# A change to a kernel

A Trainium2 kernel in raw Bass. Each change is traced through the code before it is run; then its result is given, and at the end why.

## The inputs

From the reference program:

~~~python
D_MODEL = 1024
BATCH = 1
SEQ = 128
DEPTH = 2
DEC_BATCH = 1
DEC_SEQ = 256
PAST_LEN = 128
GRID_W = 64
EPS = 1e-6
ROPE_BASE = 10000.0
N_EVEN = (DEPTH + 1) // 2
N_ODD = DEPTH // 2
DA_HEADS = 4
DA_DIM = 64
DA_WIDTH = DA_HEADS * 2 * DA_DIM
Q_BLOCK = 128
GLA_HEADS = 4
GLA_DK = 64
GLA_DV = 128
GLA_WIDTH = GLA_HEADS * GLA_DV
GLA_GATE_RANK = 16
GLA_TAU = 16.0
GLA_CHUNK = 64
MIX_WIDTH = DA_WIDTH + GLA_WIDTH
IN0_WIDTHS = (2 * DA_HEADS * DA_DIM, 2 * DA_HEADS * DA_DIM, DA_HEADS * 2 * DA_DIM,
              GLA_HEADS * GLA_DK, GLA_HEADS * GLA_DK, GLA_HEADS * GLA_DV, GLA_HEADS * GLA_DV,
              2 * GLA_GATE_RANK)
IN0_WIDTH = sum(IN0_WIDTHS)
S5_GROUP_CH = 16
S5_GROUPS = D_MODEL // S5_GROUP_CH
S5_P = 64
PEER_HEADS = 8
PEER_NKEYS = 128
PEER_N = PEER_NKEYS * PEER_NKEYS
PEER_QDIM = 256
PEER_TOPK = 16
PEER_TOKEN_BLOCK = 128
kernel_name = "hybrid_diffusion_prefix_step"
F32 = jnp.float32
~~~

The reference program's inputs, by name, type and shape:

~~~text
x_prompt: float32 [1, 128, 1024]
x_sample: float32 [1, 256, 1024]
cache_da_k: float32 [1, 1, 128, 8, 64]
cache_da_v: float32 [1, 1, 128, 4, 128]
state_gla: float32 [1, 1, 2, 4, 64, 128]
state_s5: float32 [1, 1, 2, 64, 64, 2]
c: float32 [1, 1024]
c_ctx: float32 [1024]
ada_w: float32 [2, 1024, 6144]
ada_b: float32 [2, 6144]
norm_g: float32 [2, 2, 1024]
final_norm_g: float32 [1024]
mix0_w_in: float32 [1, 1024, 3104]
mix0_w_out: float32 [1, 1024, 1024]
da_lam: float32 [1, 4, 64]
da_subln_g: float32 [1, 128]
gla_gate_up: float32 [1, 2, 16, 256]
gla_gate_bias: float32 [1, 2, 256]
gla_norm_g: float32 [1, 128]
s5_w_in: float32 [1, 1024, 1024]
s5_a_re: float32 [1, 2, 64, 64]
s5_a_im: float32 [1, 2, 64, 64]
s5_log_dt: float32 [1, 2, 64]
s5_b_re: float32 [1, 2, 64, 64, 16]
s5_b_im: float32 [1, 2, 64, 64, 16]
s5_c_re: float32 [1, 2, 64, 16, 64]
s5_c_im: float32 [1, 2, 64, 16, 64]
s5_d: float32 [1, 1024]
s5_w_out: float32 [1, 1024, 2048]
peer_w_query: float32 [2, 1024, 2048]
peer_sub_keys: float32 [2, 8, 2, 128, 128]
peer_u: float32 [2, 16384, 1024]
peer_v: float32 [2, 16384, 1024]
~~~

## The kernel

This version passes the check below. Parts that the changes do not touch are left out, as marked.

~~~python
import math
from contextlib import ExitStack
import numpy as np
import concourse.bass as bass
from concourse import mybir
from concourse.alu_op_type import AluOpType as ALU
ACT = mybir.ActivationFunctionType
F32 = mybir.dt.float32
F32R = mybir.dt.float32r
F16 = mybir.dt.float16
I32 = mybir.dt.int32
U32 = mybir.dt.uint32
X_AXIS = mybir.AxisListType.X
P = 128
D = 1024
KC = D // P
T = 384
TP = 128
NT = T // P
# ... lines 20 to 23 left out
NCH = T // CHUNK
PH = 8
TOPK = 16
NKEYS = 128
# ... lines 28 to 30 left out
EARLY_MODS = 2 * KC
# ... lines 32 to 40 left out
def constants():
# ... lines 42 to 61 left out
    row = (pos // 64).astype(np.float32)[:, None] * inv
# ... lines 63 to 67 left out
class Stage:
    def __init__(self, nc, sems, name):
        self.nc, self.sems, self.name, self.mem = nc, sems, name, ExitStack()
# ... lines 71 to 74 left out
    def sb(self, name, shape, dt=F32):
        return self.mem.enter_context(self.nc.sbuf_tensor(f"{self.name}_{name}", shape, dt))
    def ps(self, name, shape):
        return self.mem.enter_context(self.nc.psum_tensor(f"{self.name}_{name}", shape, F32))
    def sem(self, name):
        return self.sems.new(f"{self.name}_{name}")
class Semaphores:
    def __init__(self, nc):
        self.nc, self.taken = nc, []
# ... lines 84 to 90 left out
class Steps:
    def __init__(self, eng, sem, base=0):
        self.eng, self.sem, self.base, self.n = eng, sem, base, 0
# ... lines 94 to 105 left out
def modulation(nc, sems, cx, d, sp5, y, first):
    NW = 3
    N = EARLY_MODS // 4
    with Stage(nc, sems, "mod") as s:
        w = s.sb("w", [P, NW, KC, 512])
        bias, cond, sg, row = s.sb("bias", [P, EARLY_MODS]), s.sb("cond", [P, KC, 2]), s.sb("sg", [P, KC, 2]), s.sb("row", [P, NW, 512])
# ... lines 112 to 115 left out
        small, loaded = s.sem("small"), [s.sem(f"w{i}_loaded") for i in range(NW)]
        sig, silu, final = s.sem("sigmoid"), s.sem("silu"), s.sem("final_g_loaded")
        xloaded, squared, added, meant, rooted = (s.sem(x) for x in ("x_loaded", "squared", "squares_added", "meant", "rooted"))
        summed, copied, turned, stored = s.sem("summed"), s.sem("copied"), s.sem("turned"), s.sem("stored")
        own, cleared = s.sem("dve"), s.sem("rows_cleared")
        with nc.Block() as block:
            @block.sync
            def _(sp):
                sp.dma_start(cond[:], d["cond"]).then_inc(small, 16)
                sp.dma_start(sp5.raw[:], d["s5_par"]).then_inc(sp5.loaded, 16)
                sp.dma_start(sp5.h0[:], d["state_s5"]).then_inc(sp5.loaded, 16)
                sp.dma_start(cx.const[:], d["consts"][:, 0:C_KEEP]).then_inc(small, 16)
                sp.dma_start(bias[:], d["ada_b"][:, 0, 0:EARLY_MODS]).then_inc(small, 16)
                sp.dma_start(normg[:], d["norm_g"][:, 0]).then_inc(small, 16)
# ... lines 130 to 141 left out
            def _(pe):
                def turn(i):
                    pe.wait_ge(copied, i + 1)
                    if i >= NW:
                        pe.wait_ge(stored, i - NW + 1)
# ... lines 147 to 164 left out
            def _(act):
                act.wait_ge(cleared, 1)
                act.wait_ge(small, 64)
                nc.scalar.activation(sg[:], cond[:], ACT.Sigmoid).then_inc(sig, 1)
                sp5.curves(act)
                for i in range(N):
# ... lines 171 to 173 left out
                    nc.scalar.activation(row[0:2, i % NW], acc[0:2, i % NW, :], ACT.Copy).then_inc(copied, 1)
# ... lines 175 to 184 left out
            def _(dve):
                st = Steps(dve, own)
                nc.vector.memset(row[:], 0.0).then_inc(cleared, 1)
                st.done(nc.vector.memset(cx.ones[:], 1.0))
                st.done(nc.vector.memset(cx.eps[:], EPS))
                dve.wait_ge(small, 64)
# ... lines 191 to 195 left out
                def columns(i):
                    dve.wait_ge(turned, i + 1)
                    nc.vector.tensor_tensor(cx.modT[:, 4 * i:4 * i + 4, :],
                                            tr[:, i % NW].rearrange("p (b c) -> p b c", b=4)[:, :, 0:2],
                                            bias[:, 4 * i:4 * i + 4].unsqueeze(2).to_broadcast([P, 4, 2]), ALU.add).then_inc(stored, 1)
# ... lines 201 to 226 left out
                dve.wait_ge(stored, N)
# ... lines 228 to 230 left out
class First:
    N, SPLIT = 3, 2
    def __init__(self, nc, s, raw, tiles):
        self.nc, self.raw, self.tiles = nc, raw, tiles
        self.hi, self.lo = s.sb("hi", [P, self.SPLIT, KC, P]), s.sb("lo", [P, self.SPLIT, KC, P])
        self.loaded, self.high, self.split = [s.sem(f"w{i}_loaded") for i in range(self.N)], s.sem("high"), s.sem("split")
    def load(self, sp, i):
        sp.dma_start(self.raw[i], self.tiles[i]).then_inc(self.loaded[i], 16)
# ... lines 239 to 244 left out
class S5Tables:
    KEPT = KC * 5 * 8 * 8 + KC * 8 + 4 * 64
    ROT = 2 * 64 * 32
    def __init__(self, s, rotations):
        n = self.KEPT + (self.ROT if rotations else 0)
        self.all = s.sb("tab", [P, n])[:]
        self.at = 0
        self.wt = self.take(KC * 3 * QP * CH, "p (q r g s) -> p q r g s", q=KC, r=3, g=QP)
        self.vt = self.take(KC * 2 * QP * CH, "p (q r g s) -> p q r g s", q=KC, r=2, g=QP)
        self.mag8 = self.take(KC * QP, "p (q g) -> p q g", q=KC)
        self.z0 = self.take(2 * NPD, "p (r n) -> p r n", r=2)
        self.last = self.take(2 * NPD, "p (r n) -> p r n", r=2)
        self.stored = s.sem("tab_stored")
        if rotations:
            self.E = self.take(self.ROT, "p (r n m) -> p r n m", r=2, n=NPD)
# ... lines 260 to 263 left out
class S5Chain:
    TWO_PI_HI, TWO_PI_LO = 6.28125, 2 * math.pi - 6.28125
    ROUND = 1.5 * 2.0 ** 23
    def __init__(self, nc, s, tab):
        self.nc, self.tab = nc, tab
        self.raw, self.h0 = s.sb("raw", [P, 3, NPD]), s.sb("h0", [P, 2, NPD])
        self.dt, self.th, self.kk, self.r, self.s2, self.sn = (s.sb(n, [P, NPD]) for n in ("dt", "th", "kk", "r", "s2", "sn"))
        self.lr, self.li, self.den, self.t1, self.t2, self.mag, self.magc, self.inv = (
            s.sb(n, [P, NPD]) for n in ("lr", "li", "den", "t1", "t2", "mag", "magc", "inv"))
        self.rot, self.coef, self.r8 = s.sb("rot", [P, 2, NPD]), s.sb("coef", [P, 2, NPD]), s.sb("r8", [P, 2, 2, NPD])
        self.LP = s.sb("LP", [P, 2, NPD, 2 * MID + 2])
        self.ta, self.tb = s.sb("ta", [P, NPD * CS // 2]), s.sb("tb", [P, NPD * CS // 2])
        self.loaded, self.curved, self.asked, self.made = (s.sem(f"s5_{x}") for x in ("loaded", "curves", "asked", "made"))
        self.own, self.n, self.cur = s.sem("s5_dve"), 0, 0
# ... lines 278 to 280 left out
    def curves(self, act):
# ... lines 282 to 288 left out
        nc.scalar.activation(self.tab.mag8.rearrange("p q d -> p (q d)"), self.t2[:], ACT.Exp, scale=float(CH)).then_inc(self.curved, 1)
# ... lines 290 to 309 left out
    def small(self):
# ... lines 311 to 361 left out
    def rotations(self, dve, m, end):
        E, r8 = self.tab.E, self.r8
        both = lambda a: (a[:, 0], a[:, 1])
        while m < end:
# ... lines 366 to 369 left out
            part = tuple(a[:, 0:NPD * m].rearrange("p (n m) -> p n m", m=m) for a in (self.ta, self.tb))
# ... lines 371 to 400 left out
    def inner(self, dve, dr):
# ... lines 402 to 407 left out
        part = tuple(a[:, 0:NPD * CH // 2].rearrange("p (q j m) -> p q j m", q=KC, m=CH) for a in (self.ta, self.tb))
# ... lines 409 to 416 left out
def norm(nc, sems, cx, name, hi, lo, layer=0, which=0, m=None, gate=None, final=None):
    with Stage(nc, sems, name) as s:
        sq, root, rstd, h = s.sb("sq", [P, KC, T]), s.sb("root", [P, T]), s.sb("rstd", [P, T]), s.sb("h", [P, KC, T])
        ss = s.ps("ss", [P, T])
        ready, squared, summed, rooted, own, stored = (s.sem(x) for x in ("x_ready", "squared", "summed", "rooted", "dve", "stored"))
        with nc.Block() as block:
# ... lines 423 to 429 left out
            def _(act):
                for k in range(KC):
                    act.wait_ge(ready, k + 1)
# ... lines 433 to 436 left out
            def _(dve):
                st = Steps(dve, own)
                if m is None:
                    dve.sem_inc(ready, KC)
                else:
                    for k in range(KC):
# ... lines 443 to 447 left out
                        ins.then_inc(ready, 1)
# ... lines 449 to 451 left out
                dve.wait_ge(ready, KC)
                st.done(nc.vector.tensor_tensor(h[:], cx.x[:], rstd[:].unsqueeze(1).to_broadcast([P, KC, T]), ALU.mult))
                st.settle()
                for k in range(KC):
                    if final is not None:
                        nc.vector.tensor_scalar(h[:, k], h[:, k], cx.finalg[:, k:k + 1], None, ALU.mult).then_inc(stored, 1)
# ... lines 458 to 466 left out
            if final is not None:
                @block.sync
                def _(sp):
                    sp.wait_ge(stored, KC)
                    sp.dma_start(final, h[:]).then_inc(ready, 16)
                    sp.wait_ge(ready, KC + 16)
class Norm:
    def __init__(self, nc, s, cx, hi, lo, layer, which, sq, h, root, rstd):
        self.nc, self.cx, self.hi, self.lo, self.layer, self.which = nc, cx, hi, lo, layer, which
        self.sq, self.h, self.root, self.rstd = sq, h, root, rstd
        self.squared, self.summed, self.rooted, self.inverted = (s.sem(f"n_{x}") for x in ("squared", "summed", "rooted", "inverted"))
        self.scaled, self.shifted, self.high, self.ready = (s.sem(f"n_{x}") for x in ("scaled", "shifted", "high", "ready"))
# ... lines 479 to 503 left out
    def lows(self, dve):
        nc, cx = self.nc, self.cx
        for k in range(KC + 2):
# ... lines 507 to 511 left out
            if k >= 2:
                dve.wait_ge(self.high, k - 1)
                lo_part(nc, self.lo[:, k - 2], self.h[:, k - 2], self.hi[:, k - 2]).then_inc(self.ready, 1)
    def scales(self, dve):
# ... lines 516 to 519 left out
        for k in range(KC + 2):
            if k < KC:
                nc.vector.tensor_tensor(self.sq[:, k], cx.x[:, k], self.rstd, ALU.mult).then_inc(self.scaled, 1)
            if k >= 2:
                dve.wait_ge(self.high, k - 1)
                lo_part(nc, self.lo[:, k - 2], self.h[:, k - 2], self.hi[:, k - 2]).then_inc(self.ready, 1)
class Rows:
    AHEAD = 2
    def __init__(self, nc, s, cx, d, first, n, at, silu, ring, used):
        self.nc, self.cx, self.d, self.first, self.n, self.at = nc, cx, d, first, n, at
        self.silu, self.ring, self.spare = silu, ring, used
        self.filled, self.used = s.sem("silu_loaded"), s.sem("row_used")
        self.loaded = [s.sem(f"row{b}_loaded") for b in range(self.AHEAD)]
    def begin(self, sp, kept=True):
        sp.dma_start(self.silu, self.d["silu" if kept else "cond_rows"]).then_inc(self.filled, 16)
    def load(self, sp, i):
        if i >= self.AHEAD:
            sp.wait_ge(self.used, i - self.AHEAD + 1)
        sp.dma_start(self.ring[:, i % self.AHEAD], self.d["ada_rows"][self.first + i]).then_inc(self.loaded[i % self.AHEAD], 16)
# ... lines 539 to 549 left out
def mix_input(nc, sems, cx, d, w_dram, hi, lo, y, v, tab, chain, first):
    NW = 3
    NY, NV = 18, 8
    N, WITH = NY + NV, 2 * KC
    with Stage(nc, sems, "in0") as s:
# ... lines 555 to 560 left out
        with Stage(nc, sems, "row") as x:
            silu, ring, spare, vt = x.sb("silu", [P, 2, D]), x.sb("ring", [P, Rows.AHEAD, D]), x.sb("spare", [P, D]), x.sb("vt", [P, 2, T])
            x.sb("rest", [P, 2 * KC * T - 5 * D - 2 * T])
        loaded = [s.sem(f"w{i}_loaded") for i in range(NW)]
# ... lines 565 to 567 left out
        nm = Norm(nc, s, cx, hi, lo, 0, 0, y, h, None, None)
# ... lines 569 to 571 left out
        with nc.Block() as block:
            @block.sync
            def _(sp):
                for i in range(First.N, N):
# ... lines 576 to 578 left out
                    if i == NW + 2:
                        sp.wait_ge(nm.ready, KC)
# ... lines 581 to 586 left out
                    if i == 12:
                        sp.dma_start(cx.const0[:], d["consts"][:, C_KEEP:C_ALL]).then_inc(tables, 16)
                        sp.wait_ge(chain.made, 1)
                        sp.dma_start(d["s5_tab"], tab.all).then_inc(tab.stored, 16)
# ... lines 591 to 595 left out
                sp.wait_ge(tab.stored, 16)
                sp.wait_ge(tables, 16)
            @block.tensor
            def _(pe):
                def product(i):
                    u = i % NW
                    if i < First.SPLIT:
                        pe.wait_ge(first.split, i + 1)
# ... lines 604 to 608 left out
                    for k in range(KC):
                        if i == 0:
                            pe.wait_ge(nm.ready, k + 1)
# ... lines 612 to 628 left out
            def _(act):
                def high_part(i):
# ... lines 631 to 634 left out
                    else:
                        act.wait_ge(first.loaded[i], 16)
# ... lines 637 to 643 left out
                for i in range(N):
# ... lines 645 to 647 left out
                    else:
                        out = vt[:, (i - NY) % 2]
                        if i == NY:
                            act.wait_ge(nm.ready, KC)
# ... lines 652 to 692 left out
class Ahead:
    SIZE = 3 * 2 * KC * P + 2 * T
    RING = 3
    def __init__(self, nc, sems, layer):
        self.nc, self.layer = nc, layer
        with Stage(nc, sems, f"pq{layer}") as s:
            self.ur, self.uh, self.ul = (s.sb(x, [P, 2, KC, P]) for x in ("ur", "uh", "ul"))
            self.sum, self.last = s.sb("sum", [P, T]), s.sb("last", [P, T])
            self.loaded = [s.sem(f"q{b}_loaded") for b in range(2)]
            self.high, self.low, self.squared, self.added = (s.sem(f"q_{x}") for x in ("high", "low", "squared", "added"))
    def load(self, sp, d, b):
        src = d["w_query"][self.layer, b:b + 1]
        sp.dma_start(self.ur[:, b], src.rearrange("a p k m -> p (a k) m")).then_inc(self.loaded[b], 16)
# ... lines 706 to 722 left out
def mix_output(nc, sems, cx, d, hi, lo, first, ahead):
    NW, N = 4, KC
    with Stage(nc, sems, "out0") as s:
        s.sb("first", [P, 2 * First.SPLIT * KC * P])
# ... lines 727 to 732 left out
        loaded = [s.sem(f"w{i}_loaded") for i in range(NW)]
        high, split, summed, updated = (s.sem(x) for x in ("high", "split", "summed", "x_updated"))
        small, own = s.sem("small_loaded"), s.sem("dve")
# ... lines 736 to 738 left out
        with nc.Block() as block:
            @block.sync
            def _(sp):
                def load(i):
                    if i >= NW + First.N:
                        sp.wait_ge(split, i - NW - First.SPLIT + 1)
                    sp.dma_start(w[:, i % NW], d["w_out0"][i]).then_inc(loaded[i % NW], 16)
                load(First.N)
                rows.begin(sp)
                sp.dma_start(bias[:], d["ada_b"][:, 0, EARLY_MODS:EARLY_MODS + IN_ROWS + OUT_ROWS]).then_inc(small, 16)
                sp.dma_start(normg[:], d["norm_g"][:, 1]).then_inc(small, 16)
# ... lines 750 to 761 left out
            def _(dve):
# ... lines 763 to 779 left out
                dve.wait_ge(small, 32)
# ... lines 781 to 800 left out
            def _(pe):
                for i in range(N):
                    u = i % NW
                    if i < First.SPLIT:
                        pe.wait_ge(first.split, i + 1)
# ... lines 806 to 816 left out
            def _(act):
                def high_part(i):
                    u = i % NW
                    if i < First.N:
                        act.wait_ge(first.loaded[i], 16)
# ... lines 822 to 838 left out
def scan_output(nc, sems, cx, d, scanned, hi, lo, fin, ahead):
    NW, N = 4, 2 * KC
    with Stage(nc, sems, "out1") as s:
# ... lines 842 to 844 left out
        loaded = [s.sem(f"w{i}_loaded") for i in range(NW)]
        high, split, summed, updated = (s.sem(x) for x in ("high", "split", "summed", "x_updated"))
        gelud, ghigh, ready, sig, gated, kept = (s.sem(x) for x in ("gelu", "gelu_high", "inputs_ready", "sigmoid", "gated", "states_stored"))
        with nc.Block() as block:
# ... lines 849 to 860 left out
            def _(dve):
# ... lines 862 to 875 left out
                for k in range(KC):
# ... lines 877 to 879 left out
                    lo_part(nc, lo[:, k], g[:, k], hi[:, k]).then_inc(ready, 1)
# ... lines 881 to 894 left out
            def _(pe):
                for i in range(N):
# ... lines 897 to 904 left out
                    for k in range(KC):
                        if i == 0:
                            pe.wait_ge(ready, k + 1)
# ... lines 908 to 960 left out
def attention(nc, sems, cx, d, y, v, o, cache):
# ... lines 962 to 965 left out
    with Stage(nc, sems, "att") as s:
# ... lines 967 to 969 left out
        mx, nm, den, rd, rl = (s.sb(n, [P, 2, 2]) for n in ("mx", "nm", "den", "rd", "rl"))
# ... lines 971 to 973 left out
        loaded, out = cache.attention, s.sem("k_v_stored")
# ... lines 975 to 978 left out
        with nc.Block() as block:
# ... lines 980 to 1032 left out
            def _(dve):
# ... lines 1034 to 1043 left out
                def maxima(i):
# ... lines 1045 to 1049 left out
                    nc.vector.tensor_scalar(nm[:, i % 2], mx[:, i % 2], -SC, None, ALU.mult).then_inc(maxed, 1)
# ... lines 1051 to 1095 left out
class Caches:
    def __init__(self, s):
        self.ck, self.cv = s.sb("ck", [P, HEADS, P]), s.sb("cv", [P, 512])
        self.lp = s.sb("lp", [P, 4, 64])
        self.gu, self.gb, self.s0 = s.sb("gu", [16, 2, 256]), s.sb("gb", [P, 4]), s.sb("s0", [P, 4, P])
        self.ga, self.gg = s.sb("ga", [P, 1]), s.sb("gg", [P, 1])
        self.attention, self.gla = s.sem("att_loaded"), s.sem("gla_loaded")
    def load(self, sp, d):
        sp.dma_start(self.lp[:], d["da_lam"]).then_inc(self.attention, 16)
        sp.dma_start(self.ck[:], d["cache_k"]).then_inc(self.attention, 16)
        sp.dma_start(self.cv[:], d["cache_v"]).then_inc(self.attention, 16)
        sp.dma_start(self.gu[:], d["gate_up"]).then_inc(self.gla, 16)
        sp.dma_start(self.gb[:], d["gate_bias"]).then_inc(self.gla, 16)
        sp.dma_start(self.s0[:], d["state_gla"]).then_inc(self.gla, 16)
        sp.dma_start(self.ga[:], d["subln_g"]).then_inc(self.gla, 16)
        sp.dma_start(self.gg[:], d["gla_g"]).then_inc(self.gla, 16)
def gla(nc, sems, cx, d, y, v, oa, o, hi, lo, cache, first):
    QG, KG, LOW_ = 8, 10, 16
    X = 4
    FA, FG = 1.0 - (0.8 - 0.6 * math.exp(-0.3 * 0)), 1.0
    r = y[:, 12:16]
    with Stage(nc, sems, "gla") as s:
# ... lines 1118 to 1135 left out
        scored, masked, outed, ocopied, stored = (s.sem(x) for x in ("scored", "masked", "o_done", "o_copied", "stored"))
# ... lines 1137 to 1143 left out
        with nc.Block() as block:
            @block.sync
            def _(sp):
# ... lines 1147 to 1149 left out
                sp.dma_start(d["new_gla"], sf[:]).then_inc(stored, 16)
                sp.wait_ge(stored, 16)
# ... lines 1152 to 1243 left out
            def _(dve):
# ... lines 1245 to 1276 left out
                bc = b[:].rearrange("p x (c i) -> p x c i", c=NCH)
# ... lines 1278 to 1366 left out
            def _(act):
# ... lines 1368 to 1400 left out
                for k in range(HEADS):
                    high_part(k, oa[:, k])
                    if k == 1:
                        act.wait_ge(keyed, 1)
                        for i in range(First.SPLIT):
                            first.high_part(act, i)
# ... lines 1407 to 1416 left out
TH = NT * PH
NB = NKEYS
CT = 8
HALF = P // 2
LOW = 10
# ... lines 1422 to 1430 stand in the diff
class Plan:
    def __init__(self, fetched, groups, held, each, values, whole, deal):
        self.fetched = self.first = fetched
        self.folded = fetched == HALF
        self.tokens = T - fetched
        self.tiles = range(fetched // P, NT)
        self.chunks, self.parts = self.tokens // CT, self.tokens // HALF
        self.held, self.each, self.values = held, each, values
        self.stored = self.parts - held
        self.odd_stored = (self.parts + 1) // 2 - held
        self.spans = [range(sum(groups[:g]), sum(groups[:g + 1])) for g in range(len(groups))]
        assert self.spans[-1].stop == self.chunks
        self.last = GATED + len(groups)
        self.ring = self.last + TAIL
        self.whole_from = NB - self.ring if whole else NB
        self.fetches = [[] for _ in range(self.last + NB)]
        first = 0
        for a, b, n in deal:
            for i in range(n):
                self.fetches[self.last + a + i * (b - a) // n].append(first + i)
            first += n
# ... lines 1452 to 1458 stand in the diff
        self.plan, self.n = plan, n
    def place(self, ahead=0):
        return (self.n + ahead) % self.plan.ring
    def has(self, ahead):
        return self.n + ahead < NB
    def whole(self, ahead=0):
        return self.n + ahead >= self.plan.whole_from
# ... lines 1466 to 1500 stand in the diff
        v, (u, o) = self.nc.vector, divmod(i, self.OPS)
        q, kind, dr = u // 4, u // 2 % 2, u % 2
        b, n = q % 2, QP * CH
        half = slice(dr * QUAD, (dr + 1) * QUAD)
        shape = [P, QUAD, CH, GC]
        steps = lambda a: a.rearrange("p g (s c) -> p g s c", c=GC)
        chans = lambda k: self.bc[:, b, 2 * kind + k, half].unsqueeze(2).to_broadcast(shape)
        tables = lambda k: self.tab[:, b, (3 * kind + k) * n:(3 * kind + k + 1) * n].rearrange("p (g s) -> p g s", g=QP)[:, half].unsqueeze(3).to_broadcast(shape)
        re, im, part = steps(self.out[:, u % 2, 0]), steps(self.out[:, u % 2, 1]), steps(self.part[:])
        if o == 0:
# ... lines 1511 to 1517 stand in the diff
                dve.wait_ge(self.built, self.OPS * u)
            ins = v.tensor_tensor(part, chans(1), tables(1 if kind else 2), ALU.mult)
        if o == 2:
            dve.wait_ge(self.built, self.OPS * u + 2)
            ins = v.tensor_tensor(re, re, part, ALU.add)
        if o == 3:
            ins = v.tensor_tensor(im, chans(0), tables(1), ALU.mult)
        if o == 4:
            dve.wait_ge(self.built, self.OPS * u + 3)
            ins = v.tensor_tensor(part, chans(1), tables(0), ALU.mult)
        if o == 5:
            dve.wait_ge(self.built, self.OPS * u + 5)
            ins = v.tensor_tensor(im, im, part, ALU.subtract if kind else ALU.add)
        ins.then_inc(self.built, 1)
def peer(nc, sems, cx, d, layer, ahead):
    plan = PLANS[layer]
    with Stage(nc, sems, f"peer{layer}") as s:
# ... lines 1535 to 1537 left out
        s.sb("rest", [P, 2 * KC * T - D])
# ... lines 1539 to 1543 left out
class Fetch:
    def __init__(self, s, plan, layer):
        self.RING = RING_ROWS[layer]
        self.layer, self.n = layer, 2 * plan.fetched
        self.h, self.rows, odd = s.sb("fh", [P, D]), s.sb("frow", [P, self.RING, D]), s.sb("fsum", [P, D])
        self.sums = self.h[:], odd[:]
        self.index = s.sb("fidx", [P, P], U32)
        self.gate, self.act, self.weight = (s.sb(x, [P, P]) for x in ("fgate", "fact", "fw"))
        self.turned, self.copied, self.indexed, self.gated, self.moved, self.shared = (
            s.sem(f"f_{x}") for x in ("h_turned", "h_copied", "indexed", "gates", "index_moved", "gates_moved"))
        self.loaded = [s.sem(f"f_row{b}_loaded") for b in range(self.RING)]
        self.used, self.curved = s.sem("f_used"), s.sem("f_gelu")
def mix_experts(nc, s, cx, d, layer, plan, hi, lo, acc, total, ahead):
# ... lines 1557 to 1559 left out
    FROM, TOKENS, EACH, VALUES = plan.first, plan.tokens, plan.each, plan.values
    held = plan.stored * HALF
# ... lines 1562 to 1564 left out
    nm = Norm(nc, s, cx, hi, lo, layer, 1, piece[:, 0:KC], piece[:, KC:2 * KC], piece[:, 2 * KC], piece[:, 2 * KC + 1])
# ... lines 1566 to 1569 left out
    with Stage(nc, s.sems, f"ret{layer}") as x:
# ... lines 1571 to 1576 left out
        posd, bd, row = x.sb("posd", [P, T, 2], F16), x.sb("bd", [P, T, 2], F16), x.sb("row", [P, T], F16)
# ... lines 1578 to 1583 left out
        stg = x.sb("stg", [P, 2, NKEYS, HALF])
        o1, oh, ol = (x.sb(k, [P, 2, CT, P], F16) for k in ("o1", "oh", "ol"))
    with Stage(nc, s.sems, f"val{layer}") as x:
        vr, vh, vl = (x.sb(k, [P, 2, D]) for k in ("vr", "vh", "vl"))
        gr = x.sb("gr", [P, 2, plan.stored, EACH * HALF])
# ... lines 1589 to 1595 stand in the diff
        pair = x.sb("w", [P, 2, 2 * TOKENS])
        spare_vr = x.sb("more_vr", [P, VALUES - 2, D]) if VALUES > 2 else None
    edge = HALF if plan.folded else 0
    def loaded_value(n):
        return vr[:, n % VALUES] if n % VALUES < 2 else spare_vr[:, n % VALUES - 2]
    wh, wl = pair[:, :, edge:edge + TOKENS], pair[:, :, TOKENS:2 * TOKENS]
    bank = s.ps("s", [P, 2, 512])
    if layer == 0:
        silu_loaded, late_loaded, row_used = s.sem("silu_loaded"), s.sem("late_loaded"), s.sem("row_used")
        row_loaded = [s.sem(f"row{b}_loaded") for b in range(ROWS_AHEAD)]
# ... lines 1606 to 1615 left out
        s.sem(x) for x in ("gates_applied", "v_high", "v_low", "w_high", "w_low", "valued"))
    gates_dram = d["gates"]
    with nc.Block() as block:
        @block.sync
        def _(sp):
# ... lines 1621 to 1626 left out
            def gate(m):
                src = gates_dram[0:plan.stored, :, m * EACH:(m + 1) * EACH, :]
# ... lines 1629 to 1637 left out
            sp.wait_ge(nm.ready, KC)
# ... lines 1639 to 1660 left out
            def slot(z):
# ... lines 1662 to 1668 left out
                if z.has(2):
                    if (z.n + 1) % EACH == 0 and z.n + 1 + EACH < NB:
# ... lines 1671 to 1674 left out
                if layer == 0:
                    if z.n == ROWS_FROM - ROWS_AHEAD:
# ... lines 1677 to 1680 left out
                    for row in (r for r in range(LATE_MODS) if row_slot(r) - ROWS_AHEAD == z.n):
                        if row >= ROWS_AHEAD:
                            sp.wait_ge(row_used, row - ROWS_AHEAD + 1)
                        sp.dma_start(mrow[:, row % ROWS_AHEAD], d["ada_rows"][IN_ROWS + OUT_ROWS + row]).then_inc(row_loaded[row % ROWS_AHEAD], 16)
                    builds.transfers(sp, z.n)
            for n in range(NB):
# ... lines 1687 to 1693 stand in the diff
                pe.wait_ge(drained, m + 1)
                a = 0 if m < J else FROM
                o = bank[:, b, 0:T - a]
                for k in range(KC):
# ... lines 1698 to 1703 left out
                    if first:
                        pe.wait_ge(nm.ready, k + 1)
# ... lines 1706 to 1733 left out
            mm.then_inc(nm.summed, 1)
            pe.wait_ge(keys_loaded, 16)
            for j in range(J):
# ... lines 1737 to 1739 left out
                if j == 1 and plan.fetched:
                    pe.wait_ge(nm.shifted, KC)
# ... lines 1742 to 1803 left out
        def _(act):
            copy = ACT.Copy
            def high(m, b, turn, sem=uhigh):
                act.wait_ge(uload[b], turn * 16 + 16)
                act.wait_ge(scored, m + 1)
                if sem is uhigh:
# ... lines 1810 to 1828 left out
            def gates(c):
                part, at = c * CT // HALF, c * CT % HALF
                half = plan.half(part)
                if at == 0 and part >= 2:
                    if half == 0:
                        act.wait_ge(gst0, part // 2 * 16 * PIECES)
                    else:
                        act.wait_ge(gst1, part // 2 * 16)
                        act.wait_ge(gst2, part // 2 * 16 * (PIECES - 1))
# ... lines 1838 to 1844 left out
            def store_piece(c, part, k):
# ... lines 1846 to 1848 left out
                if half == 0 and k < PIECES:
                    act.dma_start(gates_dram[part][:, keys], stg[:, 0, keys]).then_inc(gst0, 16)
                elif half == 1 and k == 0:
                    act.dma_start(gates_dram[part][:, keys], stg[:, 1, keys]).then_inc(gst1, 16)
                elif half == 1 and k < PIECES:
                    act.dma_start(gates_dram[part][:, keys], stg[:, 1, keys]).then_inc(gst2, 16)
            def store_rest(part, a, b):
                act.dma_start(gates_dram[part][:, a:b], stg[:, 1, a:b]).then_inc(gst2, 16)
# ... lines 1857 to 1954 left out
        def _(dve):
            st = Steps(dve, own)
            v = nc.vector
            def best(j, half):
                x = sc if half == 0 else sc2
                for t in range(NT):
                    row = x[:, j, t] if half == 0 else x[:, j % 2, t]
                    ins = st.done(v.max(v16[:, t * PH + j // 2, j % 2, 8 * half:8 * half + 8], row))
                return st.n
            def find(j, half):
                for t in range(NT):
                    row = sc[:, j, t] if half == 0 else sc2[:, j % 2, t]
# ... lines 1967 to 1974 left out
            for j in range(J):
                dve.wait_ge(kcopied, j + 1)
                first = best(j, 0)
# ... lines 1978 to 1980 left out
                dve.wait_ge(own, first)
# ... lines 1982 to 2025 left out
            def at_least(x, a):
                row = table(a).rearrange("p (a b) -> p a b", b=2).unsqueeze(1).to_broadcast(pairs)
# ... lines 2028 to 2090 left out
            def fetched(i):
                b, k = i % ft.RING, i % plan.fetched
                row = ft.rows[:, b]
                dve.wait_ge(ft.loaded[b], 16 * (i // ft.RING + 1))
                if i < plan.fetched:
                    v.scalar_tensor_tensor(row, row, 1.0, ft.h[:], ALU.mult, ALU.mult, accum_out=ft.act[:, k:k + 1]).then_inc(ft.used, 1)
# ... lines 2097 to 2107 left out
                if k < 2:
                    v.tensor_scalar(out, row, w, None, ALU.mult).then_inc(ft.used, 1)
                else:
                    dve.wait_ge(ft.used, i - 1)
                    v.scalar_tensor_tensor(out, row, w, out, ALU.mult, ALU.add).then_inc(ft.used, 1)
# ... lines 2113 to 2161 left out
            v.memset(acc[:, 2 * plan.tiles[0]:], 0.0)
# ... lines 2163 to 2169 left out
            def modulate(row, cs):
                dve.wait_ge(row_loaded[row % ROWS_AHEAD], row // ROWS_AHEAD * 16 + 16)
                if row:
                    dve.wait_ge(row_used, row)
                else:
                    dve.wait_ge(silu_loaded, 16)
                for c in cs:
                    out = mrow[:, row % ROWS_AHEAD] if c else spare[:]
                    ins = v.scalar_tensor_tensor(out, mrow[:, row % ROWS_AHEAD], 1.0, silu[:, c], ALU.mult, ALU.mult,
                                                 accum_out=cx.modT[:, 2 * MODS - LATE_MODS + row, c:c + 1])
                if c:
                    ins.then_inc(row_used, 1)
# ... lines 2182 to 2189 left out
                st.settle()
                for h in range(2):
                    st.done(v.tensor_tensor(cx.scale[:, 1, h], one[:, h], normg[:, h].unsqueeze(2).to_broadcast([P, KC, 2]), ALU.mult))
            def slot(z):
                if z.has(1):
# ... lines 2195 to 2201 stand in the diff
                    if layer == 0:
                        builds.operations(dve, z.n)
                    if not z.whole(1):
                        value_low(z, 1)
# ... lines 2206 to 2208 left out
            for n in range(NB):
# ... lines 2210 to 2212 left out
            if plan.fetched:
                dve.wait_ge(ft.used, ft.n)
                dve.wait_ge(scored, J + NB + 2)
                st.done(v.tensor_tensor(total[:], ft.sums[0], ft.sums[1], ALU.add))
                st.settle()
def add_experts(nc, sems, cx, name, layer, plan, acc, total):
    dense = 2 * plan.tiles[0]
# ... lines 2220 to 2255 left out
CH = 8
GC = P // CH
MID = 4
NPAIR = 32
NPD = 2 * NPAIR
QUAD = 4
QP = 2 * QUAD
CP, CS = TP // CH, (T - TP) // CH
# ... lines 2264 to 2267 left out
def s5_input(nc, sems, cx, d, u, y, par):
    NW = 2
    with Stage(nc, sems, "in1") as s:
# ... lines 2271 to 2274 left out
        uq, U = s.sb("uq", [P, 2, CH, CP + CS]), s.sb("U", [CP + CS, 2, QP, CH, GC])
        acc, ss = s.ps("acc", [P, NW, 512]), s.ps("ss", [P, T])
        pa, pb = s.ps("pa", [P, 2, 512]), s.ps("pb", [P, 2, 512])
        loaded = [s.sem(f"w{i}_loaded") for i in range(NW)]
        masked, split, summed, copied = (s.sem(x) for x in ("masked", "split", "summed", "copied"))
# ... lines 2280 to 2285 stand in the diff
            return (slice(at, at + m), slice(0, m), 1) if dr == 0 else (slice(at + n + 1 - m, at + n + 1), slice(0, m), -1)
        def pre_parts(dr, at, n):
            return (slice(at + 1, at + n + 1), slice(0, n), 1) if dr == 0 else (slice(at, at + n), slice(0, n), -1)
        with nc.Block() as block:
            @block.sync
            def _(sp):
                for i in range(NW):
                    sp.dma_start(w[:, i], d["s5_w_in"][i]).then_inc(loaded[i], 16)
                sp.dma_start(E[:].rearrange("p r n m -> p (r n m)"), d["s5_tab"][:, S5Tables.KEPT:]).then_inc(tabled, 16)
# ... lines 2295 to 2304 stand in the diff
                    pe.wait_ge(split, i + 1)
                    if i >= NW:
                        pe.wait_ge(copied, i - NW + 1)
                    o = acc[:, i % NW, 0:T]
                    for k in range(KC):
                        if i == 0:
                            pe.wait_ge(nm.ready, k + 1)
# ... lines 2312 to 2315 left out
                def turn(q):
# ... lines 2317 to 2319 left out
                    for st_ in range(CH):
                        mm = pe.matmul(pa[0:CP + CS, st_ // 4, (st_ % 4) * P:(st_ % 4 + 1) * P], uq[:, q % 2, st_], cx.ident, start=True, stop=True)
                    mm.then_inc(ut, 1)
                def chunk(q):
# ... lines 2324 to 2326 left out
                    for g in range(QP):
# ... lines 2328 to 2330 left out
                nm.sums(pe, ss[:])
# ... lines 2332 to 2339 left out
            def _(act):
                def group(q):
# ... lines 2342 to 2344 left out
                    for h_ in range(2):
                        src = pa[0:CP + CS, h_, :].rearrange("k (s g c) -> k s g c", s=CH // 2, g=QP)
                        ins = nc.scalar.activation(U[:, q % 2, :, h_ * CH // 2:(h_ + 1) * CH // 2, :].rearrange("k g s c -> k s g c"), src, ACT.Copy)
# ... lines 2348 to 2354 left out
                nm.squares(act)
                nm.shifts(act, ss[:])
                for i in range(KC + 2):
# ... lines 2358 to 2362 left out
                    if i < KC:
# ... lines 2364 to 2366 left out
                        nc.scalar.activation(uq[:, i % 2], u[:, i].rearrange("p (k s) -> p s k", s=CH), ACT.Copy).then_inc(uqc, 1)
# ... lines 2368 to 2370 left out
            def _(dve):
# ... lines 2372 to 2379 left out
                def before(dr):
                    for at, n in SEQS:
                        to, fr, way = pre_parts(dr, at, n)
                        for ri in range(2):
                            m8 = par.mag8[:, :, dr * QUAD:(dr + 1) * QUAD].unsqueeze(3).to_broadcast([P, KC, QUAD, n])
# ... lines 2385 to 2390 left out
                for i in range(NW):
                    parts(i)
                for c in (0, CP + 1, SLOTS):
                    v.memset(par.uc[:, :, c:c + 1], 0.0)
                for dr, a, b, c in ((0, 0, CP + 1, SLOTS - 1), (1, CP, SLOTS - 1, CP + 1)):
# ... lines 2396 to 2414 stand in the diff
    NQ, NSTATES = KC, 14
    with Stage(nc, sems, "s5") as s:
        W, V = s.sb("W", [P, 2, 2, QP, P]), s.sb("V", [P, 2, 2, QP, P])
        wa = s.sb("wa", [P, QP, P])
        WT = s.sb("WT", [P, 2, QP, P])
        MS = s.sb("MS", [P, QP, P])
        uq, ma = s.sb("uq", [P, 2, QP, SLOTS + 1]), s.sb("ma", [P, 2, 2, QUAD, SLOTS])
        W2 = QUAD * SLOTS
# ... lines 2423 to 2425 left out
        Y, SF = s.sb("Y", [ROWS, CH, QP, GC]), s.sb("SF", [P, 2, NPD])
        tp, big, X, yp = (s.ps(n, [P, 2, 512]) for n in ("tp", "big", "X", "yp"))
# ... lines 2428 to 2433 left out
        def rot(tab, n, k):
            return tab[:, bass.ds(n, 1), k].rearrange("p a (d j) n -> p (a d) (j n)", d=2)
# ... lines 2436 to 2441 left out
        with nc.Block() as block:
            @block.sync
            def _(sp):
                def load(n, b, kind, to, sem):
                    for dr in range(2):
                        src = d["s5_wv"][bass.ds(n * 4 + (2 * kind + dr), 1)]
                        sp.dma_start(to[:, b, :, dr * QUAD:(dr + 1) * QUAD, :].rearrange("p r g m -> p r (g m)"),
                                     src.rearrange("a p r g m -> p (a r) (g m)")).then_inc(sem[b], 16)
                for b in range(2):
                    load(b, b, 0, W, wload)
                    load(b, b, 1, V, vload)
                with sp.Fori(1, NQ // 2) as i:
                    for b in range(2):
                        sp.wait_ge(product, i * 4 + (2 * b - 2))
                        load(i * 2 + b, b, 0, W, wload)
# ... lines 2457 to 2543 left out
            def _(act):
                def inputs(n, b):
                    nc.scalar.activation(uq[:, b], par.uc[:, bass.ds(n * QP, QP), :], ACT.Copy).then_inc(uqd, 1)
# ... lines 2547 to 2555 left out
                def turn_copies(n):
                    for rnd in range(4):
                        act.wait_ge(turned, n * 4 + rnd + 1)
                        ri, dr = rnd // 2, rnd % 2
                        nc.scalar.activation(WT[:, ri, dr * QUAD:(dr + 1) * QUAD, :].rearrange("p j m -> p (j m)"), tp[:, rnd % 2, :], ACT.Copy).then_inc(wtc, 1)
# ... lines 2561 to 2651 left out
class S5Parameters:
    def __init__(self, s):
        self.dskip, self.masks = s.sb("dskip", [P, KC]), s.sb("masks", [P, 2, P])
        self.tab = S5Tables(s, rotations=False)
        self.wt, self.vt, self.mag8, self.z0, self.last = self.tab.wt, self.tab.vt, self.tab.mag8, self.tab.z0, self.tab.last
        self.pre, self.post = s.sb("pre", [P, KC, 2, QP, SLOTS]), s.sb("post", [P, KC, 2, QP, SLOTS])
        self.uc = s.sb("uc", [P, 2 * NPAIR, SLOTS + 1])
def build(nc, d):
# ... lines 2660 to 2664 left out
    with Stage(nc, sems, "g") as g:
# ... lines 2666 to 2671 left out
        with Stage(nc, sems, "l0") as s:
# ... lines 2673 to 2676 left out
            with Stage(nc, sems, "s5t") as s2, Stage(nc, sems, "fw") as s3:
                tab = S5Tables(s2, rotations=True)
                chain, first = S5Chain(nc, s2, tab), First(nc, s3, [v[:, i].rearrange("p h (k c) -> p (h k) c", c=P) for i in range(NT)], d["w_in0"])
                modulation(nc, sems, cx, d, chain, y, first)
                mix_input(nc, sems, cx, d, d["w_in0"], hi, lo, y, v, tab, chain, first)
            with Stage(nc, sems, "o0") as s2:
# ... lines 2683 to 2685 left out
                with Stage(nc, sems, "fo") as s3:
                    raw = y[:, 0:KC].rearrange("p k t -> p (k t)").rearrange("p (i k c) -> p i k c", i=First.N, c=P)
                    first = First(nc, s3, [raw[:, i] for i in range(First.N)], d["w_out0"])
                gla(nc, sems, cx, d, y, v, oa, og, hi, lo, cache, first)
                mix_output(nc, sems, cx, d, hi, lo, first, ahead)
# ... lines 2691 to 2715 left out
def layouts(i):
# ... lines 2717 to 2746 left out
    bc = [i["s5_b_re"][0], i["s5_b_im"][0], i["s5_c_re"][0].transpose(0, 1, 3, 2), i["s5_c_im"][0].transpose(0, 1, 3, 2)]
    bc = np.stack([by_pair(a).reshape(P, KC, QP, GC) for a in bc], 2)
    d["s5_bc"] = np.ascontiguousarray(bc.transpose(1, 0, 2, 3, 4))
    step = np.arange(P) // GC
# ... lines 2751 to 2760 left out
def kernel(**inputs):
    import concourse.bacc as bacc
    from concourse.bass_utils import run_bass_kernel_spmd
    nc = bacc.Bacc("TRN2", target_bir_lowering=False, num_devices=1)
    arrays = layouts({k: np.asarray(v) for k, v in inputs.items()})
    d = {k: nc.dram_tensor(f"in_{k}", a.shape, F32, kind="ExternalInput").ap() for k, a in arrays.items()}
# ... lines 2767 to 2773 stand in the diff
    r = run_bass_kernel_spmd(nc, [{f"in_{k}": a for k, a in arrays.items()}], core_ids=[0]).results[0]
    y = r["out_y"].transpose(2, 1, 0).reshape(T, D)
    s5 = r["out_new_s5"].reshape(2, 64, 2, KC, 2, QUAD)
    return (
# ... lines 2778 to 2783 left out
~~~

## The check

Each version is built for the chip and then run in the instruction-level simulator with its race detector on. The run must end, and the outputs must be finite and agree with the reference within bounds. A version can fail by a data race, a semaphore race, a deadlock, NaN or inf, wrong values, a read of memory that it has not written, or a refusal by the build. The simulator fills memory that was never written with NaN and refuses most reads of bytes that still belong to an earlier tile.

## Change 1, to the kernel above

~~~diff
--- before.py
+++ after.py
@@ -1422,9 +1422,10 @@
 FIRST, HOLD, TAIL = 16, 2, 4
 GATED = FIRST + HOLD
 ROWS_AHEAD = 2
-ROWS_FROM = 6
+ROWS_FROM, ROWS_WHOLE = 6, 78
 def row_slot(row):
-    return ROWS_FROM + 2 * row
+    halves = (ROWS_WHOLE - ROWS_FROM) // 2
+    return ROWS_FROM + 2 * row if row < halves else ROWS_WHOLE + row - halves
 SOON = 32
 REST = (NKEYS - SOON) // 2
 PIECES = NKEYS // SOON
@@ -1452,7 +1453,7 @@
         assert first == 2 * fetched
     def half(self, part):
         return (part + self.parts) % 2
-PLANS = (Plan(64, [3] * 12 + [2] * 2, 0, 1, 2, False, ((0, 8, 20), (8, 92, 92), (92, NB, 16))),
+PLANS = (Plan(64, [3] * 12 + [2] * 2, 0, 1, 2, False, ((0, 8, 16), (8, 92, 88), (92, NB, 24))),
          Plan(128, [2] * 16, 1, 4, 4, True, ((0, NB, 256),)))
 class Slot:
     def __init__(self, plan, n):
@@ -1466,35 +1467,44 @@
     def turn(self, ahead):
         return (self.n + ahead) // 2
 class Builds:
-    UNITS, OPS = 4 * KC, 6
+    OPS, IN_SLOTS = 6, 6
     FROM, EACH = ROWS_FROM + 2, 2
     SIZE = 2 * 4 * 8 * 16 + 2 * 5 * 8 * 8 + 2 * 2 * 4 * P + 4 * P
-    def __init__(self, nc, s, d):
-        self.nc, self.d = nc, d
-        self.bc = s.sb("bc", [P, 2, 4, QP, GC])
-        self.tab = s.sb("tab", [P, 2, 5 * QP * CH])
-        self.out, self.part = s.sb("out", [P, 2, 2, QUAD, P]), s.sb("part", [P, QUAD, P])
+    def __init__(self, nc, s, d, first, tiles, memory=None):
+        self.nc, self.d, self.first, self.tiles, self.units = nc, d, first, tiles, 4 * tiles
+        if memory is None:
+            self.bc = s.sb("bc", [P, 2, 4, QP, GC])
+            self.tab = s.sb("tab", [P, 2, 5 * QP * CH])
+            self.out, self.part = s.sb("out", [P, 2, 2, QUAD, P]), s.sb("part", [P, QUAD, P])
+        else:
+            big, small = (a.rearrange("p k t -> p (k t)") for a in memory)
+            self.out = big[:, 0:4 * QUAD * P].rearrange("p (b r g c) -> p b r g c", b=2, r=2, g=QUAD)
+            self.bc = big[:, 4 * QUAD * P:4 * QUAD * P + 8 * QP * GC].rearrange("p (b x g c) -> p b x g c", b=2, x=4, g=QP)
+            self.tab = small[:, 0:10 * QP * CH].rearrange("p (b n) -> p b n", b=2)
+            self.part = small[:, 10 * QP * CH:10 * QP * CH + QUAD * P].rearrange("p (g c) -> p g c", g=QUAD)
         self.loaded = [s.sem(f"bc{b}_loaded") for b in range(2)]
-        self.built, self.stored = s.sem("builds"), s.sem("builds_stored")
+        self.built, self.stored = s.sem("builds"), [s.sem(f"builds_stored{b}") for b in range(2)]
     def slot_of(self, op):
         return self.FROM + op // self.EACH
     def load(self, sp, q):
-        b, n = q % 2, QP * CH
+        b, n, g = q % 2, QP * CH, self.first + q
         if q >= 2:
             sp.wait_ge(self.built, 4 * self.OPS * (q - 1))
-        sp.dma_start(self.bc[:, b], self.d["s5_bc"][q]).then_inc(self.loaded[b], 16)
-        sp.dma_start(self.tab[:, b, 0:3 * n], self.d["s5_tab"][:, q * 3 * n:(q + 1) * 3 * n]).then_inc(self.loaded[b], 16)
-        sp.dma_start(self.tab[:, b, 3 * n:5 * n], self.d["s5_tab"][:, 3 * KC * n + q * 2 * n:3 * KC * n + (q + 1) * 2 * n]).then_inc(self.loaded[b], 16)
+        sp.dma_start(self.bc[:, b], self.d["s5_bc"][self.first + q]).then_inc(self.loaded[b], 16)
+        sp.dma_start(self.tab[:, b, 0:3 * n], self.d["s5_tab"][:, g * 3 * n:(g + 1) * 3 * n]).then_inc(self.loaded[b], 16)
+        sp.dma_start(self.tab[:, b, 3 * n:5 * n], self.d["s5_tab"][:, 3 * KC * n + g * 2 * n:3 * KC * n + (g + 1) * 2 * n]).then_inc(self.loaded[b], 16)
     def transfers(self, sp, n):
-        for q in range(KC):
+        for q in range(self.tiles):
             if n == (ROWS_FROM - 2 if q < 2 else self.slot_of(4 * self.OPS * (q - 1) - 1) + 1):
                 self.load(sp, q)
-        for u in range(self.UNITS):
+        for u in range(self.units):
             if n == self.slot_of(self.OPS * (u + 1) - 1) + 1:
-                sp.wait_ge(self.built, self.OPS * (u + 1))
-                sp.dma_start(self.d["s5_wv"][u], self.out[:, u % 2]).then_inc(self.stored, 16)
+                self.store(sp, u)
+    def store(self, sp, u):
+        sp.wait_ge(self.built, self.OPS * (u + 1))
+        sp.dma_start(self.d["s5_wv"][4 * self.first + u], self.out[:, u % 2]).then_inc(self.stored[u % 2], 16)
     def operations(self, dve, n):
-        for i in range(self.UNITS * self.OPS):
+        for i in range(self.units * self.OPS):
             if self.slot_of(i) == n:
                 self.operation(dve, i)
     def operation(self, dve, i):
@@ -1511,7 +1521,7 @@
             if u % 4 == 0:
                 dve.wait_ge(self.loaded[b], 48 * (q // 2 + 1))
             if u >= 2:
-                dve.wait_ge(self.stored, 16 * (u - 1))
+                dve.wait_ge(self.stored[u % 2], 16 * (u // 2))
             ins = v.tensor_tensor(re, chans(0), tables(0), ALU.mult)
         if o == 1:
             if u:
@@ -1589,7 +1599,7 @@
         if layer == 0:
             silu, mrow, spare = x.sb("silu", [P, 2, D]), x.sb("mrow", [P, ROWS_AHEAD, D]), x.sb("spare", [P, D])
             bias, normg, one = x.sb("bias", [P, LATE_MODS]), x.sb("normg", [P, 2, KC]), x.sb("one", [P, 2, KC, 2])
-            builds = Builds(nc, x, d)
+            builds = Builds(nc, x, d, 0, Builds.IN_SLOTS)
             x.sb("kept", [P, 2 * NKEYS * HALF - 6 * D - 2 * TOKENS - (3 + ROWS_AHEAD) * D - LATE_MODS - 6 * KC - Builds.SIZE])
         else:
             x.sb("kept", [P, 2 * NKEYS * HALF - 6 * D - 2 * plan.stored * EACH * HALF])
@@ -1687,7 +1697,8 @@
                 slot(Slot(plan, n))
             sp.wait_ge(xback, 16)
             if layer == 0:
-                sp.wait_ge(builds.stored, 16 * Builds.UNITS)
+                for stored in builds.stored:
+                    sp.wait_ge(stored, 16 * (builds.units // 2))
         @block.tensor
         def _(pe):
             def product(m, b, low, base, whole=False, first=False):
@@ -2195,7 +2206,10 @@
                     apply(z, 1)
                     if layer == 0:
                         for row in range(LATE_MODS):
-                            if row_slot(row) in (z.n, z.n - 1):
+                            if row_slot(row) >= ROWS_WHOLE:
+                                if row_slot(row) == z.n:
+                                    modulate(row, (0, 1))
+                            elif row_slot(row) in (z.n, z.n - 1):
                                 modulate(row, (z.n - row_slot(row),))
                         if z.n == row_slot(LATE_MODS - 1) + 2:
                             modulated()
@@ -2280,6 +2294,8 @@
         tabled, kept = s.sem("rotations_loaded"), s.sem("kept_loaded")
         uqc, ut, uu, ub, ucd = (s.sem(n) for n in ("u_ordered", "u_turned", "u_grouped", "u_chunked", "uc_copied"))
         nm = Norm(nc, s, cx, hi, lo, 1, 0, y, h, root[:], rstd[:])
+        rest = Builds(nc, s, d, Builds.IN_SLOTS, KC - Builds.IN_SLOTS, (y, h[:]))
+        BESIDE = 5
         quads = lambda a: a.rearrange("p (q d j) n -> p q d j n", d=2, j=QUAD)
         def post_parts(dr, at, n):
             m = min(n + 1, CS)
@@ -2295,10 +2311,22 @@
                 sp.dma_start(par.tab.all, d["s5_tab"][:, 0:S5Tables.KEPT]).then_inc(kept, 16)
                 sp.dma_start(par.dskip[:], d["s5_d"]).then_inc(kept, 16)
                 sp.dma_start(par.masks[:], d["s5_masks"]).then_inc(kept, 16)
+                stored = 0
                 for i in range(NW, KC):
                     sp.wait_ge(split, i - NW + 1)
                     sp.dma_start(w[:, i % NW], d["s5_w_in"][i]).then_inc(loaded[i % NW], 16)
+                    if i == NW:
+                        sp.wait_ge(nm.ready, KC)
+                        for q in range(rest.tiles):
+                            rest.load(sp, q)
+                    while rest.OPS * (stored + 1) <= BESIDE * (i - 2 * NW + 1):
+                        rest.store(sp, stored)
+                        stored += 1
+                for u in range(stored, rest.units):
+                    rest.store(sp, u)
                 sp.wait_ge(kept, 48)
+                for b in range(2):
+                    sp.wait_ge(rest.stored[b], 16 * (rest.units // 2))
             @block.tensor
             def _(pe):
                 def product(i):
@@ -2396,19 +2424,29 @@
                     for e in (a, b):
                         v.memset(quads4(par.pre[:].rearrange("p q r g n -> p (q r) g n"), dr)[:, :, :, e:e + 1], 0.0)
                     v.memset(quads4(par.post[:].rearrange("p q r g n -> p (q r) g n"), dr)[:, :, :, c:c + 1], 0.0)
+                def beside(i):
+                    for o in range(BESIDE * (i - NW), BESIDE * (i - NW + 1)):
+                        rest.operation(dve, o)
                 nm.scales(dve)
                 parts(2)
+                beside(2)
                 dve.wait_ge(tabled, 16)
                 dve.wait_ge(kept, 48)
                 parts(3)
                 before(0)
+                beside(3)
                 parts(4)
                 before(1)
+                beside(4)
                 parts(5)
                 behind(0)
+                beside(5)
                 parts(6)
                 behind(1)
+                beside(6)
                 parts(7)
+                for o in range(BESIDE * (KC - NW - 1), rest.units * rest.OPS):
+                    rest.operation(dve, o)
 def quads4(a, dr):
     return a[:, :, dr * QUAD:(dr + 1) * QUAD, :]
 def s5_scan(nc, sems, cx, d, u, par, y, fin):
@@ -2767,7 +2805,7 @@
     d.update({k: nc.dram_tensor(f"out_{k}", s, F32, kind="ExternalOutput").ap() for k, s in OUTS.items()})
     d["s5_tab"] = nc.dram_tensor("s5_tab", (P, S5Tables.KEPT + S5Tables.ROT), F32).ap()
     d["silu"] = nc.dram_tensor("silu", (P, 2, D), F32).ap()
-    d["s5_wv"] = nc.dram_tensor("s5_wv", (Builds.UNITS, P, 2, QUAD, P), F32).ap()
+    d["s5_wv"] = nc.dram_tensor("s5_wv", (4 * KC, P, 2, QUAD, P), F32).ap()
     d["x_kept"] = nc.dram_tensor("x_kept", (P, KC, T), F32).ap()
     d["gates"] = nc.dram_tensor("gates", (2 * NT, P, NKEYS, P // 2), F32).ap()
     build(nc, d)
~~~

### Trace

1. The diff, hunk by hunk.
   - `row_slot`: rows from index 36 take one slot each, starting at 78. This touches `mrow`, `row_used` and `row_loaded`.
   - `PLANS[0]`: the deal of row fetches becomes 16, 88, 24.
   - `Builds`: it takes `first`, `tiles` and optional `memory`. `stored` becomes a pair of semaphores, and `store` is split out.
   - `operation`, o == 0: the wait moves to `stored[u % 2]`.
   - `mix_experts`: 6 tiles are built, and the end wait covers both semaphores.
   - DVE `slot`: `modulate(row, (0, 1))` for late rows.
   - `s5_input`: a second `Builds` named `rest` lives in `y` and `h`. SP loads and stores for it, and DVE runs `beside`.
   - `kernel`: `s5_wv` is sized `4 * KC`, the old `UNITS`.

2. Fetch deal. 16 + 88 + 24 = 128 = 2 * 64, so the assert `first == 2 * fetched` holds. `last` = 18 + 14 = 32. The largest index is 32 + 92 + 23 * 36 // 24 = 158, and the list has 160 entries. Fetch 64 moves from slot 48 to slot 8 + 48 * 84 // 88 = 53. Order is unchanged. The code between the two passes is left out, so its placement is not judged.

3. Row slots. `halves` = 36. Row 0 is at 6, row 35 at 76, row 36 at 78, row 37 at 79. At slots 76 and 77 DVE runs row 35 with c = 0 and c = 1; at 78 it runs row 36 with both. No row is skipped or done twice. Could a load overwrite a live row? SP loads row 36 at n = 76 after `row_used` >= 35, which is row 34 finished at slot 75. It loads row 37 at n = 77 after 36 (row 35, slot 77), and row 38 at n = 78 after 37 (row 36, slot 78). Each buffer's former row is complete. With one in-flight load per parity, `row // 2 * 16 + 16` stays exact.

4. SP at slot 78 now waits for DVE work of the same slot. Is there a cycle? DVE's `modulate` at 78 needs the row loaded at SP slot 76. In SP's slot the printed row loop follows the `z.has(2)` work and precedes only `builds.transfers`. The value for the next DVE slot is therefore issued before the stall. The gate wait lines are partly left out, but what is printed closes no cycle.

5. `modulate(row, (0, 1))` issues c = 0 (reads `mrow`, writes `spare`) and then c = 1 (reads `mrow`, writes it in place) with no wait between. Is this a hazard? It is a write after read on one engine, not a read after write. The Trainium skill's VectorE page says the next op starts only when the pipe empties, and its warning concerns same-engine reads of freshly written data. It also says an instruction that is not held starts earlier. In the elementwise in-place order, c = 1 trails c = 0 over the same addresses. The accumulator columns differ, `c:c + 1`. The next row's write to `spare` waits on `row_used` >= row. `if c: ins.then_inc` increments once, on c = 1. A small doubt remains because `Builds` waits before it rewrites `part` after a read (o == 4 waits `OPS * u + 3`). No result is read wrongly here.

6. Layer 0 `Builds`. Units = 24, ops = 144, slots 8 to 79; the last store is at slot 80, below NB = 128. Loads: q = 0 and 1 at slot 4; q = 2 at 8 + 11 + 1 = 20 with `built` >= 24, which is tile 0 finished; q = 5 at 8 + 47 + 1 = 56 with `built` >= 96. Tile 5 starts at op 120, slot 68.

7. Split `stored`. Unit 2 waits `stored[0]` >= 16 (unit 0). Unit 3 waits `stored[1]` >= 16 (unit 1). Unit 23 waits `stored[1]` >= 176, which is units 1 to 21 odd, 11 stores. Can two stores share a semaphore in flight? Unit u cannot be built before unit u - 2 has landed, so no, and the skill's DMA warning about a shared semaphore is met. End wait: 12 stores each, 16 * 12 = 192.

8. Memory of `rest`. `out` takes 4 * 4 * 128 = 2048 elements. `bc` takes 8 * 8 * 16 = 1024, ending at 3072, which is KC * T = 8 * 384. `tab` takes 640 and `part` 512, ending at 1152 in `h`. The rearranged shapes match the old ones: 2*2*4*128, 2*4*8*16, 2*320, 4*128. The declarations of `y` and `h` are left out; `Norm` indexes both by k over KC, so KC * T fits. SIZE is unchanged in layer 0.

9. Are `y` and `h` dead when reused? `Norm` takes `y` as `sq` and `h` as `h`. SP runs `sp.wait_ge(nm.ready, KC)` before `rest.load`. The eighth `ready` comes from `lo_part` of k = 7, after `high` >= 8, which follows the shifted values read from `sq`. The first DVE write to `out` is op 0, behind `loaded[0]` >= 48. The first write to `part` is op 1, behind op 0. All accesses of the norm come earlier. DVE's own `scales` precede `beside(2)`.

10. Indices of `rest`. Tiles = 2, `first` = 6, units = 8. `s5_bc[6]` and `[7]`; `s5_tab` uses g = 6 and 7 within 3 * KC * n and the next 2 * KC * n; stores go to `s5_wv[24 + u]`, 24 to 31. With layer 0's 0 to 23 all 32 entries are written. `s5_tab` was stored under `tab.stored` in `mix_input`. Only q = 0 and 1 are loaded, one into each buffer, so no refill wait is needed.

11. Operations. `beside(2)` gives ops 0 to 4, (3) 5 to 9, (4) 10 to 14, (5) 15 to 19, (6) 20 to 24; the tail starts at 5 * 5 = 25 and ends at 47. All 48 run once.

12. Deadlock between SP and DVE. The SP condition is 6 * (stored + 1) <= 5 * (i - 3).
   - i = 2, 3, 4 give -5, 0, 5: no store. i = 5 gives 10: store 0. i = 6 gives 15: store 1. i = 7 gives 20: store 2. Stores 3 to 7 follow.
   - Op 12 (unit 2) in `beside(4)` waits for store 0. SP reaches i = 5 with `split` >= 4, tiles 0 to 3, done earlier in DVE order, and `built` >= 6 is met.
   - Op 18 (unit 3) in `beside(5)` waits for store 1: i = 6 needs `split` >= 5, met by `parts(4)`, and `built` >= 12.
   - Op 24 (unit 4) in `beside(6)` waits for store 2: i = 7 needs `split` >= 6, met by `parts(5)`, and `built` >= 18.
   - `parts(7)` needs the weight DMA of i = 7, issued before store 2.
   - `nm.ready` at i = 2 needs `nm.scales`, which precedes `parts(2)`. No cycle is found, assuming `parts(i)` advances `split` as its SP wait implies.

13. End of `s5_input`. SP waits 16 * 4 = 64 on each `rest.stored`, four stores per parity. `s5_scan` reads `s5_wv` and may reuse `y` only after that block. The order is closed.

14. Weighing. The riskiest new access is the reuse of `y` and `h`, closed by `sp.wait_ge(nm.ready, KC)` and `loaded[b]`. The remaining doubts are the unwaited write after read in `modulate` and left-out users of `h` in `s5_input`. No printed line leads to a fault, so the forecast is a pass.

Verdict before the run: it passes the check (chance of passing: 80 in 100).

### Result

The version passed the check. It also gave the right result on a Trainium2 chip.

## Why change 1 passed

A near version failed with a semaphore race:

~~~text
SemaphoreRace: SP (I-16528) increments semaphore 131:in1_builds_stored from 16 to 32 and is not ordered after DVE (I-17170)'s wait for it >= 16, which can be met by SP (I-16524) (incremented it to 16) and also by this update: on hardware the wait may pass after either.
~~~

From that version to this one:

~~~diff
--- before.py
+++ after.py
@@ -1484,5 +1484,5 @@
             self.part = small[:, 10 * QP * CH:10 * QP * CH + QUAD * P].rearrange("p (g c) -> p g c", g=QUAD)
         self.loaded = [s.sem(f"bc{b}_loaded") for b in range(2)]
-        self.built, self.stored = s.sem("builds"), s.sem("builds_stored")
+        self.built, self.stored = s.sem("builds"), [s.sem(f"builds_stored{b}") for b in range(2)]
     def slot_of(self, op):
         return self.FROM + op // self.EACH
@@ -1503,5 +1503,5 @@
     def store(self, sp, u):
         sp.wait_ge(self.built, self.OPS * (u + 1))
-        sp.dma_start(self.d["s5_wv"][4 * self.first + u], self.out[:, u % 2]).then_inc(self.stored, 16)
+        sp.dma_start(self.d["s5_wv"][4 * self.first + u], self.out[:, u % 2]).then_inc(self.stored[u % 2], 16)
     def operations(self, dve, n):
         for i in range(self.units * self.OPS):
@@ -1522,5 +1522,5 @@
                 dve.wait_ge(self.loaded[b], 48 * (q // 2 + 1))
             if u >= 2:
-                dve.wait_ge(self.stored, 16 * (u - 1))
+                dve.wait_ge(self.stored[u % 2], 16 * (u // 2))
             ins = v.tensor_tensor(re, chans(0), tables(0), ALU.mult)
         if o == 1:
@@ -1698,5 +1698,6 @@
             sp.wait_ge(xback, 16)
             if layer == 0:
-                sp.wait_ge(builds.stored, 16 * builds.units)
+                for stored in builds.stored:
+                    sp.wait_ge(stored, 16 * (builds.units // 2))
         @block.tensor
         def _(pe):
@@ -2325,5 +2326,6 @@
                     rest.store(sp, u)
                 sp.wait_ge(kept, 48)
-                sp.wait_ge(rest.stored, 16 * rest.units)
+                for b in range(2):
+                    sp.wait_ge(rest.stored[b], 16 * (rest.units // 2))
             @block.tensor
             def _(pe):
~~~

The easiest place to break was the handover of the two `out` buffers. In `s5_input`, op 12 opens unit 2 and overwrites `out[:, 0]`, which the store of unit 0 may still be reading. SP issues store 1 at i = 6, which needs `split` >= 5 and `built` >= 12. `parts(4)`, whose body is left out, should give the first, and op 11 gives the second. Both come before op 12's wait, so both stores can be in flight when DVE waits.

The near version counted both on one `stored` and waited `16 * (u - 1)`, here 16. The message names that pair: the increment from 16 to 32 is not ordered after DVE's wait for >= 16. The Trainium skill's DMA page gives the hardware rule: engines add their increments one by one, and two DMAs on one semaphore can fill a count before the first is complete. Unit 0's buffer could then be overwritten early.

Here `self.stored[u % 2]` and `16 * (u // 2)` decide it. Unit 2 waits for store 0 alone. Store 2 adds to the same semaphore only after `built` >= 18, which lies behind that wait, so at most one store per semaphore is in flight.

The kernel before the change had the single semaphore too, in layer 0 only. There the stores went out by slot, and the lines that order SP slots against DVE slots are partly left out, so its exact protection is not printed.

The trace in hindsight. The forecast was right. Step 7 decided it: unit `u` cannot be built before the store of `u - 2` has landed, so no semaphore carries two stores. Step 2 left the `Fetch` placement open, step 12 assumed that `parts(i)` advances `split`, and steps 8, 9 and 13 rested on left-out declarations, norm lines or `s5_scan` details. The pass settles the checker side of these and of the unwaited write after read in step 5. The chip run gave the right result as well, which shows no harm there but is no proof for every timing.

To carry over. When double-buffered DMA stores are moved to a new schedule, check whether the next store can be issued before the consumer's wait on the previous one. If it can, and its increment is not ordered after the previous store's increment either, give each buffer its own completion semaphore, with a wait that counts only that buffer's stores.
